# A change to a kernel

A Trainium2 kernel in Tile for eight cores. Each change is traced through the code before it is run; then its result is given, and at the end why.

## The inputs

From the reference program:

~~~python
D_MODEL = 1024
BATCH = 1
SEQ = 512
DEPTH = 1
CHUNK = 64
GDN_HEADS = 4
GDN_DK = 128
GDN_DV = 128
CONV_W = 4
GLA_HEADS = 4
GLA_DK = 64
GLA_DV = 128
GLA_RANK = 16
GLA_NORMALIZER = 16.0
HGRN_HEADS = 4
HGRN_EXPAND = 128
HGRN_DV = 128
LB_FLOOR = 1e-30
N_EXPERTS = 16
N_GROUPS = 4
EXPERTS_PER_GROUP = N_EXPERTS // N_GROUPS
TOP_K = 2
D_FF = 256
ALPHA = (2.0 * DEPTH) ** 0.25
BETA = (8.0 * DEPTH) ** -0.25
LN_EPS = 1e-5
RMS_EPS = 1e-6
GDN_QK = GDN_HEADS * GDN_DK
GDN_V = GDN_HEADS * GDN_DV
GLA_QK = GLA_HEADS * GLA_DK
GLA_V = GLA_HEADS * GLA_DV
HGRN_QK = HGRN_HEADS * HGRN_EXPAND
HGRN_V = HGRN_HEADS * HGRN_DV
SPLIT_SIZES = (GDN_QK, GDN_QK, GDN_V, GDN_HEADS, GDN_HEADS, GDN_V,
               GLA_QK, GLA_QK, GLA_V, GLA_RANK, GLA_V,
               HGRN_QK, HGRN_QK, HGRN_V, HGRN_V,
               D_MODEL, D_MODEL, D_MODEL)
SPLIT_POINTS = tuple(int(v) for v in np.cumsum(SPLIT_SIZES)[:-1])
IN_WIDTH = int(sum(SPLIT_SIZES))
~~~

The reference program's inputs, by name, type and shape, before any split over the cores:

~~~text
x: bfloat16 [1, 512, 1024]
ln0_g: bfloat16 [1024]
ln0_b: bfloat16 [1024]
w_in: bfloat16 [1, 1024, 8728]
gdn_conv: bfloat16 [1, 4, 1536]
gdn_a_log: bfloat16 [1, 4]
gdn_dt_bias: bfloat16 [1, 4]
gdn_norm: bfloat16 [1, 128]
gla_w2: bfloat16 [1, 16, 256]
gla_b2: bfloat16 [1, 256]
gla_norm: bfloat16 [1, 128]
hgrn_lb_logits: bfloat16 [1, 512]
hgrn_norm: bfloat16 [1, 128]
w_br_a: bfloat16 [1, 512, 1024]
w_br_b: bfloat16 [1, 512, 1024]
w_br_c: bfloat16 [1, 512, 1024]
w_out: bfloat16 [1, 1024, 1024]
ln1_g: bfloat16 [1, 1024]
ln1_b: bfloat16 [1, 1024]
w_router: bfloat16 [1024, 16]
router_bias: bfloat16 [16]
w_gate: bfloat16 [1, 16, 1024, 256]
w_up: bfloat16 [1, 16, 1024, 256]
w_down: bfloat16 [1, 16, 256, 1024]
ln2_g: bfloat16 [1, 1024]
ln2_b: bfloat16 [1, 1024]
~~~

## The kernel

This version passes the check below. Parts that the changes do not touch are left out, as marked.

~~~python
from contextlib import contextmanager
import numpy as np
import ml_dtypes
import concourse.bass as bass
from concourse import mybir
BF = mybir.dt.bfloat16
F32 = mybir.dt.float32
ACTF = mybir.ActivationFunctionType
OP = mybir.AluOpType
AX = mybir.AxisListType
ALL = ("core_a", "core_b", "hbm")
G8 = [list(range(8))]
ALPHA = 2.0 ** 0.25
LN_EPS = 1e-5
RMS_EPS = 1e-6
LB_FLOOR = 1e-30
DIAG_CLAMP = 38.0
A_Q, A_K, A_V, A_BETA, A_DT, A_G = 0, 512, 1024, 1536, 1540, 1544
B_Q, B_K, B_V, B_LR, B_G = 2056, 2312, 2568, 3080, 3096
C_Q, C_F, C_I, C_G, M_A = 3608, 4120, 4632, 5144, 5656
def input_shard_spec():
    return {"x": (None, ALL, None), "w_gate": (None, ALL, None, None),
            "w_up": (None, ALL, None, None), "w_down": (None, ALL, None, None)}
def _bf(a):
    return np.asarray(a, dtype=np.float32).astype(ml_dtypes.bfloat16)
def _masks():
    j = np.arange(128)[:, None]
    i = np.arange(128)[None, :]
    ident = (i == j)
    strict = (i > j)
# ... lines 31 to 33 left out
    for s in (16, 32, 64, 128):
        offs.append((i // s == j // s) & (j % s < s // 2) & (i % s >= s // 2))
    d16 = (i >= j) & (i // 16 == j // 16)
    selr = np.zeros((128, 4, 64))
# ... lines 38 to 42 left out
def kernel(tc, ins, outs):
# ... lines 44 to 48 left out
    def enter(c):
        ctx.append(c)
        return c.__enter__()
    P = enter(tc.sbuf_pool(name="sb", bufs=1))
    psum = {}
    pools = [P]
    def sb(shape, dt, name, tag=None):
        return pools[-1].tile(shape, dt, name=name, tag=tag or name)
    def pg(shape, name, dt=F32):
        return psum["g"].tile(shape, dt, name=name, tag="g")
    def pp(shape, name, dt=F32):
        return psum["p"].tile(shape, dt, name=name, tag="p")
    def pq(shape, name, dt=F32):
        return psum["q"].tile(shape, dt, name=name, tag="q")
    @contextmanager
    def scratch(name, g, p, q):
        with tc.sbuf_pool(name="sb" + name, bufs=1) as own, tc.psum_pool(name="pg" + name, bufs=g) as g_, \
                tc.psum_pool(name="pp" + name, bufs=p) as p_, tc.psum_pool(name="pq" + name, bufs=q) as q_:
            pools.append(own)
            psum.update(g=g_, p=p_, q=q_)
            yield
            pools.pop()
    V, S_, T, GP = nc.vector, nc.scalar, nc.tensor, nc.gpsimd
    NOSYNC = mybir.DependencyInfo(mybir.DependencyClass.NoSync, mybir.DependencyReason.DATA)
    SYNC = mybir.DependencyInfo(mybir.DependencyClass.Sync, mybir.DependencyReason.DATA)
    phases = [[] for _ in range(8)]
    heads = {}
    def restart():
        for n in range(8):
            phases[n] = []
        heads.clear()
    def act(out, in_, func, bias=0.0, scale=1.0, ph=1, **kw):
        r = S_.activation(out, in_, func, bias=bias, scale=scale, **kw)
        if ph in heads:
            tc.add_manual_dep(r.ins, heads[ph], NOSYNC, reason="act table order")
        elif ph:
            for n in phases[ph - 1]:
                tc.add_manual_dep(r.ins, n, NOSYNC, reason="act table order")
        phases[ph].append(r.ins.name)
        return r
    def table(name, ph):
        r = S_.preload_act_table_set(name)
        if ph:
            for n in phases[ph - 1]:
                tc.add_manual_dep(r.ins, n, NOSYNC, reason="act table order")
        phases[ph].append(r.ins.name)
        heads[ph] = r.ins.name
    NM = 8
    mk = nc.inline_tensor(_masks(), name="masks")
    id_d = nc.inline_tensor(_bf(np.eye(128)), name="identity")
    selE_d = nc.inline_tensor(_bf(np.repeat(np.eye(16)[:, :, None], 128, axis=2)), name="selE")
    pi = np.arange(128)
    comb = 0.5 * (pi[:, None] % 64 == pi[None, :] % 64)
    triu_d = nc.inline_tensor(np.concatenate([np.triu(np.ones((128, 128))), comb], axis=1).astype(np.float32), name="triu")
    resets = np.ones((128, 512), np.float32)
# ... lines 104 to 107 left out
    S_.dma_start(out=xs[:], in_=ins["x"][0])
    identb_t = sb([128, 128], BF, "identb")
    identb = identb_t[:]
    S_.dma_start(out=identb, in_=id_d[:])
    ln0g = sb([128, 8], BF, "ln0g")
    ln0b = sb([128, 8], BF, "ln0b")
# ... lines 114 to 122 left out
    def M(n):
        return masks[:, n * 128:(n + 1) * 128]
    maskS, m8T, m8, off16, off32, off64, off128, d16 = [M(n) for n in range(NM)]
    selr = masks[:, NM * 128:].rearrange("p (t o) -> p t o", t=4)
    def bc4(m, n=4):
        return m.unsqueeze(1).to_broadcast([128, n, 128])
    snd = sb([128, 6, 512], BF, "snd")
    with tc.psum_pool(name="ppL", bufs=1) as pl:
# ... lines 131 to 133 left out
        ps_wm = pl.tile([128, 512], F32, name="ps_wm", tag="w")
        for _ in range(11):
# ... lines 136 to 146 left out
        def bnstats(x_t, n, name):
            st = sb([64, 2, 6], F32, name + "st")
            for u in range(2):
                V.bn_stats(st[:, u, :], x_t[:, u * 512:(u + 1) * 512])
            mv = sb([64, 2], F32, name + "mv")
            V.bn_aggr(mv[:], st[:])
            return mv
# ... lines 154 to 163 left out
        identf = sb([128, 128], F32, "identf")
        V.tensor_copy(identf[:], identb)
        hTm = P.tile([128, 8, 64], BF, name="hTm", tag="hTm")
        pt0 = pp([128, 8, 64], "pt0", BF)
        for k in range(8):
            T.transpose(pt0[:, k, :], xn0[:, k * 128:(k + 1) * 128], identb[0:64, 0:64])
        for k in range(8):
            if k % 4 < 2:
                V.tensor_scalar(hTm[:, k, :], pt0[:, k, :], g0f[:, k:k + 1], b0f[:, k:k + 1], OP.mult, OP.add)
            else:
                hTm_w = act(hTm[:, k, :], pt0[:, k, :], ACTF.Identity, bias=b0f[:, k:k + 1], scale=g0f[:, k:k + 1], ph=0)
        def after_h(r):
            tc.add_manual_dep(r.ins, hTm_w.ins.name, SYNC, reason="exchange first")
            return r
    hT = sb([128, 8, 8, 64], BF, "hT")
    with tc.collective(replica_groups=G8, shared_outs=[hT[:]], sems=2) as cc:
        for i_ in range(2):
            half = hT[:, :, 4 * i_:4 * i_ + 4, :].rearrange("p r k t -> p r (k t)")
            inc = cc.remote_dma_broadcast_einops(half, hTm[:, 4 * i_:4 * i_ + 4, :].rearrange("p k t -> p (k t)"),
                                                 remote_sem=cc.sems[i_], repeat="R p f -> S p R f")
            cc.wait_inc(cc.sems[i_], inc, acquire=[half])
# ... lines 185 to 217 left out
    def arm_gdn():
        h = pid % 4
        restart()
        W = sb([128, 8, 898], BF, "Wg")
        L_AQ, L_AV, L_AG, L_M, L_BD = 0, 128, 256, 384, 896
# ... lines 223 to 225 left out
        def ldw(loc, off, n):
            return sp.dma_start(out=W[:, :, loc:loc + n], in_=w[:, :, off])
# ... lines 228 to 247 left out
        def proj(ps, loc, ks_, wt_=W):
            for k in ks_:
                T.matmul(ps[:], wt_[:, k, loc:loc + 128], hT[:, :, k, :], start=k == 0, stop=k == 7)
        tg = sb([128, 512], F32, "tg")
        def filler():
            ps_gt = pq([128, 512], "ps_gt")
            for k in range(8):
                proj(ps_gt, L_AG, [k])
# ... lines 256 to 258 left out
            for j in range(4):
                ps_m = pq([128, 512], "ps_m%d" % j)
                for k in range(8):
                    proj(ps_m, L_M + 128 * j, [k])
# ... lines 263 to 268 left out
        def fill(n):
            for _ in range(n):
                next(fillers, None)
        def dwk(u):
            for k in range(4):
                V.tensor_scalar(dw[:, u, k, :], identb, cwf[:, u, k:k + 1], None, OP.mult)
        def convm(u):
            ps_cv = pg([128, 4, 128], "ps_cv%d" % u)
            for c in range(4):
                for k in range(4):
                    T.matmul(ps_cv[:, c, :], xs_[u][:, c * 128 + k:c * 128 + k + 128], dw[:, u, k, :], start=k == 0, stop=k == 3)
            return ps_cv
        def silu2(u, ps_cv):
            th = sb([128, 4, 128], F32, "th%d" % u)
            act(th[:], ps_cv[:], ACTF.Tanh, scale=0.5)
            V.scalar_tensor_tensor(kq2[:, 4 * u:4 * u + 4, :] if u < 2 else v2[:], th[:], 1.0, ps_cv[:], OP.add, OP.mult)
        def bk(t_):
            return t_.unsqueeze(2).to_broadcast([128, 4, 128])
        with tc.manual_schedule(engines={mybir.EngineType.PE, mybir.EngineType.DVE, mybir.EngineType.Activation, mybir.EngineType.Pool}):
            ps_wg = pq([128, 512], "ps_wg")
            for _ in range(16):
                T.matmul(ps_wg[:], wz[:, 0:128], wz[:], start=True, stop=True)
# ... lines 291 to 295 left out
            dwk(0)
            ps_bd = pp([128, 4, 2], "ps_bd")
            ps_k = pg([128, 512], "ps_k")
            def bdm(hk):
                for k in range(4 * hk, 4 * hk + 4):
                    for r in range(8):
                        T.matmul(ps_bd[64 * (r % 2):64 * (r % 2) + 64, r // 2, :], hT[:, r, k, :], W[:, k, L_BD:L_BD + 2],
                                 start=k == 0 and r < 2, stop=k == 7, skip_group_check=True)
# ... lines 304 to 311 left out
            zt = sb([128, 4], F32, "zt")
            V.tensor_scalar(zt[:], bd[:, :, 1], al[:, 1:2], None, OP.add)
            za = sb([128, 4], F32, "za")
            act(za[:], zt[:], ACTF.Abs, ph=0)
# ... lines 316 to 320 left out
            cv_k = convm(0)
            V.tensor_scalar(beta[:], beta[:], 1.0, None, OP.add)
            V.reciprocal(beta[:], beta[:])
            V.scalar_tensor_tensor(za[:], zt[:], 0.0, za[:], OP.max, OP.add)
            gdec = sb([128, 4], F32, "gdec")
            V.tensor_scalar(gdec[:], za[:], expA[:], -1.0, OP.mult, OP.mult)
            ps_c = pp([128, 8], "ps_c")
            T.matmul(ps_c[:, 0:4], triu[:, 0:128], gdec[:], start=True, stop=True)
            T.matmul(ps_c[:, 4:8], ones_f[:], gdec[:], start=True, stop=True)
# ... lines 330 to 333 left out
            for c in range(4):
                V.tensor_scalar(dg[:, c, :], identf[:], cum[:, c:c + 1], None, OP.mult)
            ecum = sb([128, 4], F32, "ecum")
            elast = sb([128, 4], F32, "elast")
# ... lines 338 to 351 left out
            V.reduce_sum(ss[:, 0:4], sq[:, 0:4, :], axis=AX.X)
            V.tensor_scalar(ss[:, 0:4], ss[:, 0:4], 4 * RMS_EPS, None, OP.add)
            GP.tensor_tensor(ss[:, 0:4], ss[:, 0:4], nhalf[:, 0:4], OP.pow)
            cv_q = convm(1)
            ps_v = pp([128, 512], "ps_v")
            proj(ps_v, L_AV, range(8))
            dd = dg
# ... lines 359 to 366 left out
            for c in range(4):
                V.tensor_scalar(kn[:, c, :], kq2[:, c, :], ss[:, c:c + 1], None, OP.mult)
            V.scalar_tensor_tensor(sc[:, 1, :], ss[:, 0:4], -1.0, beta[:], OP.mult, OP.mult)
            for c in range(4):
                V.tensor_scalar(knb[:, c, :], kq2[:, c, :], sc[:, 1, c:c + 1], None, OP.mult)
            def transp4(src, pt):
                for c in range(4):
                    T.transpose(pt[:, c, :], src[:, c, :], identb)
                return pt
            th1 = sb([128, 4, 128], F32, "th1")
# ... lines 377 to 388 left out
            for c in range(4):
                T.matmul(ps_A[:, c, :], knT[:, c, :], knbT[:, c, :], start=True, stop=True)
            def hal(name, tag=None):
                return [sb([128, 2, 128], BF, name + str(u), (tag or name) + str(u))[:] for u in range(2)]
            def mmh(name, *terms):
                ps = pg([128, 2, 128], name)
                for c in range(2):
                    for i, (l, r) in enumerate(terms):
                        lt = l if l is identb else l[:, c, :]
                        rt = r if r is identb else r[:, c, :]
                        T.matmul(ps[:, c, :], lt, rt, start=i == 0, stop=i == len(terms) - 1)
                return ps
            idb2 = identb.unsqueeze(1).to_broadcast([128, 2, 128])
            Pm, PT, PTI, P2, P2T, IP4 = [hal(n) for n in ("Pm", "PT", "PTI", "P2", "P2T", "IP4")]
            X = [hal("X%d" % l, "X%d_" % (l % 2)) for l in range(4)]
            XT = [hal("XT%d" % l, "XT%d_" % (l % 2)) for l in range(5)]
            YT = hal("YT")
            Yl = [hal("Yl%d" % l, "Yl%d_" % (l % 2)) for l in range(4)]
            NT = sb([128, 4, 128], BF, "NT")
# ... lines 408 to 415 left out
            for u in range(2):
                pt_ = pg([128, 2, 128], "pt_P%d" % u, BF)
                for c in range(2):
                    T.transpose(pt_[:, c, :], PT[u][:, c, :], identb)
                S_.copy(Pm[u], pt_[:])
                GP.tensor_tensor(PTI[u], PT[u], idb2, OP.add)
            fill(1)
            noff, noff_t = [], []
            for l, m in enumerate((off16, off32, off64, off128)):
                t_ = sb([128, 4, 128], BF, "noff%d" % l)
                noff_t.append(t_)
                noff.append([t_[:, 0:2, :], t_[:, 2:4, :]])
                if l == 0:
                    GP.tensor_tensor(t_[:], NT[:], bc4(m), OP.mult)
# ... lines 430 to 438 left out
            for u in range(2):
                p2 = mmh("ps_p4", (P2T[u], P2[u]), (identb, identb))
                p1 = mmh("ps_yt", (P2[u], PT[u]), (identb, P2T[u]))
                S_.copy(IP4[u], p2[:])
                V.tensor_tensor(YT[u], p1[:], PTI[u], OP.add)
            cv_v = convm(2)
            for c in range(2, 4):
                act(sq[:, 4 + c, :], kq2[:, 4 + c, :], ACTF.Square, accum_out=ss[:, 4 + c:5 + c])
            V.tensor_scalar(ss[:, 4:8], ss[:, 4:8], 4 * RMS_EPS, None, OP.add)
            for u in range(2):
                p1 = mmh("ps_x", (YT[u], IP4[u]))
                p2 = mmh("ps_xt", (IP4[u], YT[u]))
                S_.copy(X[0][u], p1[:])
# ... lines 452 to 460 left out
            for l in range(4):
                if l == 2:
                    pt_qn = transp4(qn, pp([128, 4, 128], "pt_qn", BF))
                    ps_Q = pp([128, 4, 128], "ps_Q")
                for u in range(2):
                    py = mmh("ps_yl%d" % l, (noff[l][u], X[l][u]))
# ... lines 467 to 473 left out
                if l < 3:
                    for u in range(2):
                        p1 = mmh("ps_xn%d" % l, (XT[l][u], Yl[l][u]), (identb, X[l][u]))
                        S_.copy(X[l + 1][u], p1[:])
                for u in range(2):
                    p2 = mmh("ps_xtn%d" % l, (Yl[l][u], XT[l][u]))
                    V.tensor_tensor(XT[l + 1][u], p2[:], XT[l][u], OP.add)
                if l == 0:
                    V.tensor_scalar(ss[:, 4:8], ss[:, 4:8], 128.0 ** -0.5, None, OP.mult)
                    for c in range(4):
                        V.tensor_scalar(qn[:, c, :], kq2[:, 4 + c, :], ss[:, 4 + c:5 + c], None, OP.mult)
                    GP.tensor_tensor(decI[:], dec[:], bc4(identb), OP.add)
                    V.tensor_scalar(sc[:, 0, :], beta[:], 0.5, None, OP.mult)
                    V.scalar_tensor_tensor(sc[:, 2, :], sc[:, 1, :], -1.0, ecum[:], OP.mult, OP.mult)
                    V.tensor_tensor(sc[:, 3, :], ss[:, 0:4], ektl[:], OP.mult)
# ... lines 489 to 492 left out
                if l == 2:
                    for c in range(4):
                        V.tensor_scalar(vb[:, c, :], v2[:, c, :], sc[:, 0, c:c + 1], None, OP.mult)
                if l == 2:
                    for c in range(4):
# ... lines 498 to 506 left out
            MT = sb([128, 4, 128], BF, "MT")
            GT = sb([128, 4, 128], BF, "GT")
            Sg = sb([128, 4, 128], BF, "Sg")
            def w_(c):
                T.matmul(ps_w[:, c, :], XTf[c], kbe[:, c, :], start=True, stop=True)
            def u_(c):
                T.matmul(ps_u[:, c, :], XTf[c], vb[:, c, :], start=True, stop=True)
# ... lines 514 to 534 left out
            for c in (1, 2, 3):
                T.matmul(ps_G[:, c, :], wt[:, c, :], atT[:, c, :], start=True, stop=True)
            ps_oA = pp([128, 4, 128], "ps_oA")
            fill(1)
            def o_(c):
                T.matmul(ps_oA[:, c, :], ut[:, c, :], atT[:, c, :], start=True, stop=c == 0)
                if c:
                    T.matmul(ps_oA[:, c, :], Sg[:, c, :], GT[:, c, :], start=False, stop=True)
            def Sc_(c):
                ps_Sc = pg([128, 128], "ps_S%d" % c)
                T.matmul(ps_Sc[:], ks[:, c, :], ut[:, c, :], start=True, stop=False)
                T.matmul(ps_Sc[:], MT[:, c, :], Sg[:, c, :], start=False, stop=True)
                V.tensor_copy(Sg[:, c + 1, :], ps_Sc[:])
# ... lines 548 to 561 left out
    def arm_hg():
        h = pid % 4
        restart()
        W = sb([128, 8, 1168], BF, "Wh")
        L_CF, L_LR, L_BQ, L_BK, L_TOK, L_CQ, L_CG, L_BG, L_M = 0, 128, 144, 208, 272, 528, 656, 784, 912
# ... lines 567 to 572 left out
        def ldw(loc, off, n):
            return sp.dma_start(out=W[:, :, loc:loc + n], in_=w[:, :, off])
# ... lines 575 to 594 left out
        def projT(ps, loc, m, wt_=W):
            for k in range(8):
                T.matmul(ps, wt_[:, k, loc:loc + m], hT[:, :, k, :], start=k == 0, stop=k == 7)
# ... lines 598 to 602 left out
        lbm = sb([128, 4], F32, "lbm")
        V.tensor_scalar(lbm[:, 0:1], lb[:, 0:1], LB_FLOOR, None, OP.max)
        V.tensor_scalar(lbm[:, 1:2], lb[:, 0:1], -1.0, 1.0, OP.mult, OP.add)
        qsc = 0.5 * 128.0 ** -0.5
        V.tensor_scalar(lbm[:, 2:3], lb[:, 0:1], qsc, -qsc, OP.mult, OP.add)
        V.tensor_scalar(lbm[:, 3:4], lb[:, 0:1], -qsc, qsc, OP.mult, OP.add)
        ps_f = pp([128, 512], "ps_f")
        projT(ps_f[:], 0, 128, W1)
        Ef = sb([128, 512], F32, "early5")
        act(Ef[:], ps_f[:], ACTF.Exp, scale=-1.0, ph=0)
        V.tensor_scalar(Ef[:], Ef[:], 1e19, None, OP.min)
        L1 = sb([128, 512], F32, "early6")
        sigf = sb([128, 512], F32, "early7")
# ... lines 616 to 618 left out
        act(lgf[:], sigf[:], ACTF.Ln, bias=lbm[:, 0:1], scale=lbm[:, 1:2], ph=0)
        ps_lr = pp([16, 512], "ps_lr")
        projT(ps_lr[:], L_LR, 16)
        lrT = sb([16, 512], BF, "lrT")
        S_.copy(lrT[:], ps_lr[:])
        b2f = sb([128, 1], F32, "b2f")
        V.tensor_copy(b2f[:], b2[:])
        ps_l = pp([128, 256], "ps_l")
        for u in range(2):
            T.matmul(ps_l[64 * u:64 * u + 64, :], w2[:], lrT[:, 256 * u:256 * u + 256], start=True, stop=True)
# ... lines 629 to 639 left out
        for x_ in range(2):
            ps_ti = pq([128, 512], "ps_ti%d" % x_)
            projT(ps_ti[:], L_TOK + 128 * x_, 128)
            vT = sb([128, 512], BF, "vT%d" % x_)
            S_.copy(vT[:], ps_ti[:])
            ps_t = pp([128, 4, 128], "ps_t%d" % x_, BF)
            for c in range(4):
                T.transpose(ps_t[:, c, :], vT[:, c * 128:(c + 1) * 128], identb)
            V.tensor_copy(vtok[:, x_], ps_t[:])
        def diag_attn(nm, width, lg, lscale, qb, kb, vcol, stacked, z6, slot):
            n = width
            EN = V if stacked else GP
# ... lines 652 to 654 left out
            D = sb([128, n], F32, nm + "D16")
# ... lines 656 to 666 left out
            for li, sz in enumerate((128, 64, 32)):
                ko, qo = z6[:, 2 * li, :], z6[:, 2 * li + 1, :]
                hf = sz // 2
                Dl = sb([128, n], F32, nm + "Dl%d" % sz)
                cb = cumt[:].rearrange("p (b s) -> p b s", s=sz)
                db = Dl[:].rearrange("p (b s) -> p b s", s=sz)
                nb = n // sz
                mid = cb[:, :, hf - 1:hf].to_broadcast([128, nb, hf])
                EN.tensor_tensor(db[:, :, 0:hf], mid, cb[:, :, 0:hf], OP.subtract)
                EN.tensor_tensor(db[:, :, hf:sz], cb[:, :, hf:sz], mid, OP.subtract)
                el = sb([128, n], BF, nm + "el%d" % sz)
                act(el[:], Dl[:], ACTF.Exp, scale=lscale)
                eb = el[:].rearrange("p (b s) -> p b s", s=sz)
                V.tensor_tensor(ko.rearrange("p (b s) -> p b s", s=sz)[:, :, 0:hf], eb[:, :, 0:hf],
                                kb[:].rearrange("p (b s) -> p b s", s=sz)[:, :, 0:hf], OP.mult)
                V.tensor_tensor(qo.rearrange("p (b s) -> p b s", s=sz)[:, :, hf:sz], eb[:, :, hf:sz],
                                qb[:].rearrange("p (b s) -> p b s", s=sz)[:, :, hf:sz], OP.mult)
                kos.append(ko)
                qos.append(qo)
            eq = sb([128, n], BF, nm+"eq")
            act(eq[:], cumt[:], ACTF.Exp, scale=lscale)
# ... lines 688 to 697 left out
            def sl(t_, c, a=0, b=128):
                if stacked:
                    return t_[64 * (c // 2):64 * (c // 2) + 64, (c % 2) * 128 + a:(c % 2) * 128 + b]
                return t_[:, c * 128 + a:c * 128 + b]
# ... lines 702 to 704 left out
            for u, cs in enumerate(groups):
                ps_D = pp([128, ng, 128], nm + "psD%d" % u)
                ps_O = pp([128, ng, 128], nm + "psO%d" % u)
                for i, c in enumerate(cs):
                    T.matmul(ps_D[:, i, :], sl(en, c), sl(ep, c), start=True, stop=True)
                for i, c in enumerate(cs):
                    T.matmul(ps_O[:, i, :], sl(kos[0], c), sl(qos[0], c), start=True, stop=False, skip_group_check=True)
                    for b in range(2):
                        T.matmul(ps_O[64 * b:64 * b + 64, i, 64 * b:64 * b + 64], sl(kos[1], c, 64 * b, 64 * b + 64),
                                 sl(qos[1], c, 64 * b, 64 * b + 64), start=False, stop=False, skip_group_check=True)
                    for b in range(4):
                        T.matmul(ps_O[32 * b:32 * b + 32, i, 32 * b:32 * b + 32], sl(kos[2], c, 32 * b, 32 * b + 32),
                                 sl(qos[2], c, 32 * b, 32 * b + 32), start=False, stop=b == 3, skip_group_check=True)
                Au = At[:, cs[0]:cs[0] + ng, :]
                V.tensor_tensor(Au, ps_D[:], bc4(d16, ng), OP.mult)
                V.tensor_tensor(Au, ps_O[:], Au, OP.add)
            dk = 64 if stacked else 128
            pt_k = pp([128, 4, dk], nm + "ptk", BF)
            kst = sb([128, 4, dk], BF, nm + "kst")
            if stacked:
                for u in range(2):
                    T.transpose(pt_k[:, 2 * u:2 * u + 2, :].rearrange("p a b -> p (a b)"), ek[:, u * 128:(u + 1) * 128], identb)
                S_.copy(kst[:].rearrange("p (hh cc) d -> p cc hh d", hh=2), pt_k[:].rearrange("p (cc hh) d -> p cc hh d", cc=2))
            else:
                for c in range(4):
                    T.transpose(pt_k[:, c, :], ek[:, c * 128:(c + 1) * 128], identb)
                S_.copy(kst[:], pt_k[:])
            vv = vtok[:, vcol]
            ps_U = pp([128, 3, 128], nm + "psU")
            Sf = sb([128, 4, 128], F32, nm + "Sf")
            Sb = sb([128, 4, 128], BF, nm + "Sb")
            def part(c):
                return slice(64 * (c // 2), 64 * (c // 2) + 64) if stacked else slice(0, 128)
            for c in range(3):
                T.matmul(ps_U[part(c), c, :], kst[:, c, :], vv[:, c, :], start=True, stop=True)
            V.tensor_copy(Sb[part(1), 1, :], ps_U[part(0), 0, :])
            V.tensor_copy(Sf[part(0), 1, :], ps_U[part(0), 0, :])
            for c in (1, 2):
                dlc = dl[part(c), (c % 2 if stacked else c):(c % 2 if stacked else c) + 1]
                V.scalar_tensor_tensor(Sf[part(c), c + 1, :], Sf[part(c), c, :], dlc, ps_U[part(c), c, :], OP.mult, OP.add)
                V.tensor_copy(Sb[part(c + 1), c + 1, :], Sf[part(c), c + 1, :])
                if stacked and c == 1:
                    V.tensor_copy(Sf[part(2), 2, :], Sf[part(1), 2, :])
            for u, cs in enumerate(groups):
                ps_o = pp([128, ng, 128], nm + "pso%d" % u)
                for i, c in enumerate(cs):
                    T.matmul(ps_o[:, i, :], vv[:, c, :], At[:, c, :], start=True, stop=c == 0)
                    if c:
                        T.matmul(ps_o[:, i, :], Sb[part(c), c, :], sl(qi, c), start=False, stop=True)
                S_.copy(snd[:, slot, cs[0] * 128:(cs[0] + ng) * 128], ps_o[:].rearrange("p c i -> p (c i)"))
        ps_cq = pq([128, 512], "ps_cq")
        projT(ps_cq[:], L_CQ, 128)
        thq = sb([128, 512], F32, "thq")
        act(thq[:], ps_cq[:], ACTF.Tanh, scale=0.5)
        cqb = sb([128, 512], BF, "cqb")
        V.scalar_tensor_tensor(cqb[:], thq[:], 1.0, ps_cq[:], OP.add, OP.mult)
        kcb = sb([128, 512], BF, "kcb")
        GP.tensor_scalar(kcb[:], sigf[:], lbm[:, 2:3], lbm[:, 3:4], OP.mult, OP.add)
        diag_attn("c", 512, lgf, 1.0, cqb, kcb, 0, False, zc, 0)
        ps_bq = pq([128, 256], "ps_bq")
        ps_bk = pq([128, 256], "ps_bk")
        for ps, loc in ((ps_bq, L_BQ), (ps_bk, L_BK)):
            for u in range(2):
                for k in range(8):
                    T.matmul(ps[64 * u:64 * u + 64, :], W[:, k, loc:loc + 64], hT[:, 4 * u:4 * u + 4, k, :], start=k == 0, stop=k == 7)
        bqb = sb([128, 256], BF, "bqb")
        bkb = sb([128, 256], BF, "bkb")
        S_.mul(bqb[:], ps_bq[:], 0.125)
        S_.copy(bkb[:], ps_bk[:])
        diag_attn("b", 256, la, 1.0 / 16.0, bqb, bkb, 1, True, zb, 2)
        for u, loc in enumerate((L_CG, L_BG)):
            ps_gt = pq([128, 512], "ps_gt%d" % u)
            projT(ps_gt[:], loc, 128)
            tg = sb([128, 512], F32, "tg%d" % u)
            act(tg[:], ps_gt[:], ACTF.Tanh, scale=0.5)
            V.scalar_tensor_tensor(snd[:, 1 + 2 * u, :], tg[:], 1.0, ps_gt[:], OP.add, OP.mult)
        for j in range(2):
            ps_m = pq([128, 512], "ps_m%d" % j)
            projT(ps_m[:], L_M + 128 * j, 128)
            act(snd[:, 4 + j, :], ps_m[:], ACTF.Tanh, scale=0.5)
        load2()
    with tc.If(sel_arm < 4) as cmp:
        with scratch("G", 5, 1, 2):
            arm_gdn()
    with cmp.Else():
        with scratch("H", 1, 4, 3):
            arm_hg()
    tc.no_sync_barrier()
    tc_scr = scratch("T", 4, 2, 2)
    enter(tc_scr)
    rcv = sb([128, 8, 6, 64], BF, "rcv")
    with tc.collective(replica_groups=G8, shared_outs=[rcv[:]], sems=3) as cc:
        for i_, slots in enumerate(((0, 2), (1, 3), (4, 5))):
            inc = 0
            for j in slots:
                inc += cc.remote_dma_broadcast_einops(rcv[:, :, j, :], snd[:, j, :].rearrange("p (s t) -> p s t", s=8),
                                                      remote_sem=cc.sems[i_], rearrange="R p S t -> S p R t")
            cc.wait_inc(cc.sems[i_], inc, acquire=[rcv[:, :, j, :] for j in slots])
    restart()
    table("natural_log_exp_and_others", 2)
    GP.tensor_scalar(gnh[:], gn[:], 0.25 / ALPHA, None, OP.mult)
    ones_b = sb([128, 128], BF, "ones_b")
    GP.memset(ones_b[:], 1.0)
    yb = sb([128, 8, 64], BF, "yb")
    with tc.manual_schedule(engines={mybir.EngineType.PE, mybir.EngineType.DVE, mybir.EngineType.Activation}):
        sq = sb([128, 12, 64], BF, "sq3")
        rr = sb([128, 12, 64], BF, "rr3")
        z = sb([128, 12, 64], BF, "z3")
        lr_ = sb([128, 12, 64], F32, "lnr")
        ps_wa = pq([128, 512], "ps_wa")
        for _ in range(9):
            T.matmul(ps_wa[:], identb, hTm[:].rearrange("p k t -> p (k t)"), start=True, stop=True)
        grp = [(slice(0, 4), slice(0, 4), 0), (slice(4, 8), slice(4, 8), 0), (slice(8, 12), slice(4, 8), 2)]
        ps_s = []
        for x_, (o, r, sl) in enumerate(grp):
            sq_w = V.tensor_tensor(sq[:, o, :], rcv[:, r, sl, :], rcv[:, r, sl, :], OP.mult)
            if x_ < 2:
                r_ = sp.dma_start(out=wd[:, 2 * x_:2 * x_ + 2, :], in_=ins["w_down"][0, x_].rearrange("(f p) n -> p f n", p=128))
                tc.add_manual_dep(r_.ins, sq_w.ins.name, SYNC, reason="exchange first")
            ps_s.append((pp if x_ < 2 else pq)([128, 4, 64], "ps_s%d" % x_))
            T.matmul(ps_s[x_][:], ones_b[:], sq[:, o, :], start=True, stop=True)
        def ln_(x_):
            act(lr_[:, grp[x_][0], :], ps_s[x_][:], ACTF.Ln, bias=epsr[:], scale=1.0 / 128.0, ph=2)
        def ex_(x_):
            act(rr[:, grp[x_][0], :], lr_[:, grp[x_][0], :], ACTF.Exp, scale=-0.5, ph=2)
        ln_(0)
        ex_(0)
        ln_(1)
        ln_(2)
        ex_(1)
        ex_(2)
        for x_, (o, r, sl) in enumerate(grp):
            V.scalar_tensor_tensor(z[:, o, :], rcv[:, r, sl, :], gnh[:, x_:x_ + 1], rcv[:, r, sl + 1, :], OP.mult, OP.mult)
        for x_, (o, r, sl) in enumerate(grp):
            V.tensor_tensor(z[:, o, :], z[:, o, :], rr[:, o, :], OP.mult)
        acc = None
        for x_ in range(3):
            yx = sb([128, 8, 64], F32, "yx%d" % x_) if x_ < 2 else yb
            tmp = yx if x_ == 0 else sb([128, 8, 64], F32, "ytmp%d" % x_)
            for u in range(2):
                ps_b = pg([128, 4, 64], "ps_b%d%d" % (x_, u))
                for dc in range(4):
                    for f in range(4):
                        T.matmul(ps_b[:, dc, :], wbr[:, x_, f, (4 * u + dc) * 128:(4 * u + dc + 1) * 128], z[:, 4 * x_ + f, :], start=f == 0, stop=f == 3)
                q = slice(4 * u, 4 * u + 4)
                if x_ == 1:
                    V.scalar_tensor_tensor(tmp[:, q, :].rearrange("p (r j) t -> p r j t", j=2), rcv[:, 4 + 2 * u:6 + 2 * u, 4:6, :], 1.0,
                                           ps_b[:].rearrange("p (r j) t -> p r j t", j=2), OP.add, OP.mult)
                else:
                    V.scalar_tensor_tensor(tmp[:, q, :], rcv[:, x_ + u, 2:6, :], 1.0, ps_b[:], OP.add, OP.mult)
                if x_:
                    (GP if x_ == 1 else V).tensor_tensor(yx[:, q, :], tmp[:, q, :], acc[:, q, :], OP.add)
            acc = yx
        ps_x1 = pp([128, 512], "ps_x1")
        for u in range(2):
            for kk in range(4):
                T.matmul(ps_x1[64 * u:64 * u + 64, kk * 128:(kk + 1) * 128], hTm[:, 4 * u + kk, :], identb, start=kk == 0, stop=False, skip_group_check=True)
        for k in range(8):
            for u in range(2):
                T.matmul(ps_x1[64 * u:64 * u + 64, :], yb[:, k, :], wo[:, k, u * 512:(u + 1) * 512], start=False, stop=k == 7, skip_group_check=True)
        def ln_stats(ps_x, name, ph):
            st = sb([128, 6], F32, name + "st")
            V.bn_stats(st[:], ps_x[:])
            mv = sb([128, 2], F32, name + "mv")
            V.bn_aggr(mv[:], st[:])
            V.scalar_tensor_tensor(mv[:, 1:2], mv[:, 0:1], mv[:, 0:1], mv[:, 1:2], OP.mult, OP.add)
            ps_m = pp([128, 2], name + "psm")
            T.matmul(ps_m[:], triu[:, 128:256], mv[:], start=True, stop=True)
            mo = sb([128, 3], F32, name + "mo")
            V.tensor_copy(mo[:, 0:2], ps_m[:])
            V.scalar_tensor_tensor(mo[:, 2:3], mo[:, 0:1], mo[:, 0:1], mo[:, 1:2], OP.mult, OP.subtract)
            act(mo[:, 2:3], mo[:, 2:3], ACTF.Ln, bias=epsa[:], scale=-1.0, ph=ph)
            act(mo[:, 2:3], mo[:, 2:3], ACTF.Exp, scale=-0.5, ph=ph)
            return mo
        mo1 = ln_stats(ps_x1, "ln1", 2)
        table("exp_and_others", 3)
        xn1 = sb([128, 512], BF, "xn1")
        V.tensor_scalar(xn1[:], ps_x1[:], mo1[:, 0:1], mo1[:, 2:3], OP.subtract, OP.mult)
        l1f = sb([128, 2, 8], F32, "l1f")
        V.tensor_copy(l1f[:], ln1c[:])
        pt1 = pp([128, 4, 128], "pt1", BF)
        for kk in range(4):
            T.transpose(pt1[:, kk, :], xn1[:, kk * 128:(kk + 1) * 128], identb)
        h1m = sb([128, 2, 8, 32], BF, "h1m")
        pt1v = pt1[:].rearrange("p kk (u hf t) -> p hf u kk t", u=2, hf=2)
        h1T = wbr[:, 0].rearrange("p f n -> p (f n)").rearrange("p (hf r k t) -> p hf r k t", hf=2, r=8, k=8)
        cAll = sb([16, 8, 64], BF, "cAll")
        for hf in range(2):
            a_ = sb([128, 2, 4, 32], F32, "aff1%d" % hf)
            V.tensor_tensor(a_[:], pt1v[:, hf], l1f[:, 0, :].rearrange("p (u kk) -> p u kk", u=2).unsqueeze(3).to_broadcast([128, 2, 4, 32]), OP.mult)
            V.tensor_tensor(h1m[:, hf], a_[:].rearrange("p u kk t -> p (u kk) t"), l1f[:, 1, :].unsqueeze(2).to_broadcast([128, 8, 32]), OP.add)
        cb = sb([128, 2, 8, 64], BF, "cb")
        hm = sb([128, 4, 4, 8, 16], BF, "hm")
        rY = [wbr[:, 1, t, :] for t in range(4)]
        sY = [wbr[:, 2, t, :] for t in range(4)]
        def gu_mm(hf, j):
            e, f = j // 2, j % 2
            p1 = pg([128, 8, 32], "ps_1%d%d" % (hf, j))
            p2 = pg([128, 8, 32], "ps_2%d%d" % (hf, j))
            for k in range(8):
                T.matmul(p1[:], wg[:, e, k, f * 128:(f + 1) * 128], h1T[:, hf, :, k, :], start=k == 0, stop=k == 7)
            for k in range(8):
                T.matmul(p2[:], wu[:, e, k, f * 128:(f + 1) * 128], h1T[:, hf, :, k, :], start=k == 0, stop=k == 7)
            return p1, p2
        def gu_act(hf, j, p1, p2):
            e = j // 2
            tt = sb([128, 8, 32], F32, "mt%d" % (j % 2))
            act(tt[:], p1[:], ACTF.Tanh, scale=0.5, ph=3)
            sg = sb([128, 8, 32], BF, "ms%d" % (j % 2))
            V.scalar_tensor_tensor(sg[:], tt[:], 1.0, p1[:], OP.add, OP.mult)
            hr = sb([128, 8, 32], BF, "mh%d" % (j % 2))
            V.tensor_tensor(hr[:], sg[:], p2[:], OP.mult)
            def scale():
                V.tensor_tensor(hm[:, j, 2 * hf:2 * hf + 2].rearrange("p t r q -> p r t q"), hr[:].rearrange("p r (t q) -> p r t q", t=2),
                                cb[:, e, :, 32 * hf:32 * hf + 32].rearrange("p r (t q) -> p r t q", t=2), OP.mult)
            return scale
        def combine_cast():
            for e in range(2):
                ps_cb = pq([128, 512], "ps_cb%d" % e)
                T.matmul(ps_cb[:], selE[:, e, :], cAll[:].rearrange("p r t -> p (r t)"), start=True, stop=True)
                S_.copy(cb[:, e].rearrange("p r t -> p (r t)"), ps_cb[:])
        def down(t):
            for u in range(2):
                ps_y = pp([128, 512], "ps_y%d%d" % (t, u))
                for j in range(4):
                    T.matmul(ps_y[:], hm[:, j, t].rearrange("p r q -> p (r q)"), wd[:, j, u * 512:(u + 1) * 512], start=j == 0, stop=j == 3)
                (S_.copy if u == 0 else V.tensor_copy)(sY[t][:, u * 512:(u + 1) * 512], ps_y[:])
        def sum_res():
            for u in range(2):
                for kk in range(4):
                    for hf in range(2):
                        T.matmul(ps_x2[64 * u + 32 * hf:64 * u + 32 * hf + 32, kk * 128:(kk + 1) * 128], h1m[:, hf, 4 * u + kk, :], identb,
                                 start=kk == 0, stop=False, skip_group_check=True)
        def sum_in(t):
            for u in range(2):
                T.matmul(ps_x2[64 * u:64 * u + 64, :], selr[:, t, :], rY[t][:, u * 512:(u + 1) * 512], start=False, stop=t == 3, skip_group_check=True)
        with tc.collective(replica_groups=G8, shared_outs=[h1T, cAll[:]], sems=3) as cc:
            for hf in range(2):
                inc = cc.remote_dma_broadcast_einops(h1T[:, hf].rearrange("p r k t -> p r (k t)"), h1m[:, hf].rearrange("p k t -> p (k t)"),
                                                     remote_sem=cc.sems[hf], repeat="R p f -> S p R f")
                cc.wait_inc(cc.sems[hf], inc, acquire=[h1T[:, hf]])
            ps_r = pp([64, 16], "ps_r")
            for hf in range(2):
                for k in range(8):
                    T.matmul(ps_r[32 * hf:32 * hf + 32, :], h1m[:, hf, k, :], wr[:, k, :], start=k == 0, stop=k == 7, skip_group_check=True)
            scs = sb([64, 16], F32, "scs")
            act(scs[:], ps_r[:], ACTF.Tanh, scale=0.5, ph=3)
            V.tensor_scalar(scs[:], scs[:], 0.5, 0.5, OP.mult, OP.add)
            sel = sb([64, 4, 4], F32, "sel")
            V.tensor_tensor(sel[:].rearrange("p a b -> p (a b)"), scs[:], rb[:], OP.add)
            mx = sb([64, 4, 2], F32, "mx")
            mn = sb([64, 4, 2], F32, "mn")
            V.tensor_tensor(mx[:], sel[:, :, 0:2], sel[:, :, 2:4], OP.max)
            V.tensor_tensor(mn[:], sel[:, :, 0:2], sel[:, :, 2:4], OP.min)
            t4 = sb([64, 5, 4], F32, "t4")
            V.tensor_tensor(t4[:, 0, :], mx[:, :, 0], mx[:, :, 1], OP.max)
            V.tensor_tensor(t4[:, 1, :], mx[:, :, 0], mx[:, :, 1], OP.min)
            V.tensor_tensor(t4[:, 2, :], mn[:, :, 0], mn[:, :, 1], OP.max)
            V.tensor_tensor(t4[:, 1, :], t4[:, 1, :], t4[:, 2, :], OP.max)
            V.tensor_tensor(t4[:, 3, :], t4[:, 0, :], t4[:, 1, :], OP.add)
            gm = sb([64, 1], F32, "gm")
            V.reduce_max(gm[:], t4[:, 3, :], axis=AX.X)
            V.tensor_scalar(t4[:, 4, :], t4[:, 3, :], gm[:], None, OP.is_ge)
            emask = sb([64, 4, 4], F32, "emask")
            V.tensor_tensor(emask[:], sel[:], t4[:, 1, :].unsqueeze(2).to_broadcast([64, 4, 4]), OP.is_ge)
            V.tensor_tensor(emask[:], emask[:], t4[:, 4, :].unsqueeze(2).to_broadcast([64, 4, 4]), OP.mult)
            cmb = sb([64, 16], F32, "cmb")
            V.tensor_tensor(cmb[:], emask[:].rearrange("p a b -> p (a b)"), scs[:], OP.mult)
            wsum = sb([64, 1], F32, "wsum")
            V.reduce_sum(wsum[:], cmb[:], axis=AX.X)
            V.reciprocal(wsum[:], wsum[:])
            cmbb = sb([64, 16], BF, "cmbb")
            V.tensor_scalar(cmbb[:], cmb[:], wsum[:], 0.5 / ALPHA, OP.mult, OP.mult)
            ps_w2 = pp([128, 512], "ps_warm")
            for _ in range(4):
                T.matmul(ps_w2[:], xn1[:, 0:128], xn1[:], start=True, stop=True)
            pend = [gu_mm(0, 0)]
            pt_c = pp([16, 64], "pt_c", BF)
            T.transpose(pt_c[:], cmbb[:], identb[0:64, 0:64])
            cmT = sb([16, 64], BF, "cmT")
            V.tensor_copy(cmT[:], pt_c[:])
            inc = cc.remote_dma_broadcast_einops(cAll[:], cmT[:], remote_sem=cc.sems[2], repeat="R p f -> S p R f")
            cc.wait_inc(cc.sems[2], inc, acquire=[cAll[:]])
        pend.append(gu_mm(0, 1))
        sc0 = gu_act(0, 0, *pend[0])
        sc1 = gu_act(0, 1, *pend[1])
        pend.append(gu_mm(0, 2))
        combine_cast()
        ps_x2 = pq([128, 512], "ps_x2")
        sc0()
        sc1()
        pend.append(gu_mm(0, 3))
        gu_act(0, 2, *pend[2])()
        sum_res()
        gu_act(0, 3, *pend[3])()
        with tc.collective(replica_groups=G8, shared_outs=[wbr[:, 1]], sems=4) as cc:
            def piece(t):
                down(t)
                inc = cc.remote_dma_broadcast_einops(rY[t], sY[t], remote_sem=cc.sems[t], rearrange="R (S p) c -> S (R p) c")
                cc.wait_inc(cc.sems[t], inc, acquire=[rY[t]])
            pend = [gu_mm(1, 0)]
            piece(0)
            gu_act(1, 0, *pend[0])()
            piece(1)
            for j in range(1, 4):
                pend.append(gu_mm(1, j))
                gu_act(1, j, *pend[j])()
                if j > 1:
                    sum_in(j - 2)
            table("natural_log_exp_and_others", 4)
            piece(2)
            piece(3)
            sum_in(2)
            sum_in(3)
        mo2 = ln_stats(ps_x2, "ln2", 4)
        xg = sb([128, 512], F32, "xg")
        fin = sb([128, 2, 256], BF, "fin")
        fv = wo[:, 0:4, :].rearrange("p a b -> p (a b)").rearrange("p (q r n) -> p q r n", q=2, r=8)
        for q in range(2):
            V.scalar_tensor_tensor(xg[:, 256 * q:256 * q + 256], ps_x2[:, 256 * q:256 * q + 256], mo2[:, 0:1], ln2r[:, 0, 256 * q:256 * q + 256], OP.subtract, OP.mult)
        with tc.collective(replica_groups=G8, shared_outs=[fv], sems=2) as cc:
            for q in range(2):
                V.scalar_tensor_tensor(fin[:, q, :], xg[:, 256 * q:256 * q + 256], mo2[:, 2:3], ln2r[:, 1, 256 * q:256 * q + 256], OP.mult, OP.add)
                inc = cc.remote_dma_broadcast_einops(fv[:, q], fin[:, q, :], remote_sem=cc.sems[q], repeat="R p f -> S p R f")
                cc.wait_inc(cc.sems[q], inc, acquire=[fv[:, q]])
        for q in range(2):
            for u in range(2):
                (sp if u == 0 else S_).dma_start(out=outs[0][0].rearrange("(r t) (u q n) -> u q t r n", r=8, u=2, q=2)[u, q], in_=fv[64 * u:64 * u + 64, q])
    for c in reversed(ctx):
        c.__exit__(None, None, None)
~~~

## The check

Each version is built for the chip and then run in the instruction-level simulator with its race detector on. The run must end, and the outputs must be finite and agree with the reference within bounds. A version can fail by a data race, a semaphore race, a deadlock, NaN or inf, wrong values, a read of memory that it has not written, or a refusal by the build. The simulator fills memory that was never written with NaN and refuses most reads of bytes that still belong to an earlier tile. Tile gives a tile its slot at its first write; tiles of one tag take their slots in the order in which the code first writes them, while other ready work may be reordered; a deadlock over slots is found when the kernel is built.

## Change 1, to the kernel above

~~~diff
--- before.py
+++ after.py
@@ -862,7 +862,11 @@
         for k in range(8):
             for u in range(2):
                 T.matmul(ps_x1[64 * u:64 * u + 64, :], yb[:, k, :], wo[:, k, u * 512:(u + 1) * 512], start=False, stop=k == 7, skip_group_check=True)
-        def ln_stats(ps_x, name, ph):
+        ps_w1 = pp([128, 512], "ps_w1")
+        def warm(n):
+            for _ in range(n):
+                T.matmul(ps_w1[:], identb, hTm[:].rearrange("p k t -> p (k t)"), start=True, stop=True)
+        def ln_stats(ps_x, name, ph, warm_=None):
             st = sb([128, 6], F32, name + "st")
             V.bn_stats(st[:], ps_x[:])
             mv = sb([128, 2], F32, name + "mv")
@@ -870,13 +874,16 @@
             V.scalar_tensor_tensor(mv[:, 1:2], mv[:, 0:1], mv[:, 0:1], mv[:, 1:2], OP.mult, OP.add)
             ps_m = pp([128, 2], name + "psm")
             T.matmul(ps_m[:], triu[:, 128:256], mv[:], start=True, stop=True)
+            if warm_ is not None:
+                warm_()
             mo = sb([128, 3], F32, name + "mo")
             V.tensor_copy(mo[:, 0:2], ps_m[:])
             V.scalar_tensor_tensor(mo[:, 2:3], mo[:, 0:1], mo[:, 0:1], mo[:, 1:2], OP.mult, OP.subtract)
             act(mo[:, 2:3], mo[:, 2:3], ACTF.Ln, bias=epsa[:], scale=-1.0, ph=ph)
             act(mo[:, 2:3], mo[:, 2:3], ACTF.Exp, scale=-0.5, ph=ph)
             return mo
-        mo1 = ln_stats(ps_x1, "ln1", 2)
+        warm(5)
+        mo1 = ln_stats(ps_x1, "ln1", 2, lambda: warm(7))
         table("exp_and_others", 3)
         xn1 = sb([128, 512], BF, "xn1")
         V.tensor_scalar(xn1[:], ps_x1[:], mo1[:, 0:1], mo1[:, 2:3], OP.subtract, OP.mult)
@@ -885,6 +892,7 @@
         pt1 = pp([128, 4, 128], "pt1", BF)
         for kk in range(4):
             T.transpose(pt1[:, kk, :], xn1[:, kk * 128:(kk + 1) * 128], identb)
+        warm(3)
         h1m = sb([128, 2, 8, 32], BF, "h1m")
         pt1v = pt1[:].rearrange("p kk (u hf t) -> p hf u kk t", u=2, hf=2)
         h1T = wbr[:, 0].rearrange("p f n -> p (f n)").rearrange("p (hf r k t) -> p hf r k t", hf=2, r=8, k=8)
@@ -897,12 +905,14 @@
         hm = sb([128, 4, 4, 8, 16], BF, "hm")
         rY = [wbr[:, 1, t, :] for t in range(4)]
         sY = [wbr[:, 2, t, :] for t in range(4)]
-        def gu_mm(hf, j):
+        def gu_mm(hf, j, mid=None):
             e, f = j // 2, j % 2
             p1 = pg([128, 8, 32], "ps_1%d%d" % (hf, j))
             p2 = pg([128, 8, 32], "ps_2%d%d" % (hf, j))
             for k in range(8):
                 T.matmul(p1[:], wg[:, e, k, f * 128:(f + 1) * 128], h1T[:, hf, :, k, :], start=k == 0, stop=k == 7)
+            if mid is not None:
+                mid()
             for k in range(8):
                 T.matmul(p2[:], wu[:, e, k, f * 128:(f + 1) * 128], h1T[:, hf, :, k, :], start=k == 0, stop=k == 7)
             return p1, p2
@@ -975,17 +985,14 @@
             V.reciprocal(wsum[:], wsum[:])
             cmbb = sb([64, 16], BF, "cmbb")
             V.tensor_scalar(cmbb[:], cmb[:], wsum[:], 0.5 / ALPHA, OP.mult, OP.mult)
-            ps_w2 = pp([128, 512], "ps_warm")
-            for _ in range(4):
-                T.matmul(ps_w2[:], xn1[:, 0:128], xn1[:], start=True, stop=True)
+            warm(5)
+            pt_c = pp([16, 64], "pt_c", BF)
             pend = [gu_mm(0, 0)]
-            pt_c = pp([16, 64], "pt_c", BF)
-            T.transpose(pt_c[:], cmbb[:], identb[0:64, 0:64])
+            pend.append(gu_mm(0, 1, lambda: T.transpose(pt_c[:], cmbb[:], identb[0:64, 0:64])))
             cmT = sb([16, 64], BF, "cmT")
             V.tensor_copy(cmT[:], pt_c[:])
             inc = cc.remote_dma_broadcast_einops(cAll[:], cmT[:], remote_sem=cc.sems[2], repeat="R p f -> S p R f")
             cc.wait_inc(cc.sems[2], inc, acquire=[cAll[:]])
-        pend.append(gu_mm(0, 1))
         sc0 = gu_act(0, 0, *pend[0])
         sc1 = gu_act(0, 1, *pend[1])
         pend.append(gu_mm(0, 2))
~~~

### Trace

1. The diff, hunk by hunk.
 - Hunk 1: a new tile `ps_w1 = pp([128, 512], "ps_w1")`, pool tag "p", F32. A helper `warm(n)` issues n matmuls into it from `identb` and `hTm`. `ln_stats` gains a parameter `warm_`.
 - Hunk 2: inside `ln_stats`, `warm_()` runs after the `ps_m` matmul. `warm(5)` is called before `ln_stats`, and `warm(7)` goes in as the lambda for "ln1".
 - Hunk 3: `warm(3)` after the four `pt1` transposes.
 - Hunk 4: `gu_mm` gains `mid`, called between its two groups of eight matmuls.
 - Hunk 5: `ps_w2` (tag "p") and its four matmuls are removed and `warm(5)` stands in their place. `pt_c` is now made before `gu_mm(0, 0)`. `gu_mm(0, 1)` moves into the collective, with the `pt_c` transpose as its `mid`.

2. Operands of `warm`. `identb` is [128, 128] BF in SBUF and is loaded by `S_.dma_start(out=identb, in_=id_d[:])`. `hTm` is [128, 8, 64] BF; its eight columns are written by the `V.tensor_scalar` and `act` lines before the first exchange. Rearranged it is [128, 512], and the output is 512 fp32 = 2048 bytes. The Trainium skill's PSUM page gives 2 KiB per bank as the limit of one matmul output, so the matmul is legal. The passing code already feeds the same two operands to `ps_wa`, and both are written well before that. `hTm` comes from pool `P`, whose exit is at the end of the kernel. No later line shown writes it, so no value changes.

3. Which bank does `ps_w1` take? The tail runs under `tc_scr = scratch("T", 4, 2, 2)`. Its signature is `scratch(name, g, p, q)`, so g has 4 slots, p has 2 and q has 2: eight banks, all of PSUM. `pp` always uses `tag="p"`, so every `pp` tile of the tail competes for two slots.

 Before the change, tag "p" is first written in this order:
 - `ps_s0`, `ps_s1` (the grp loop, `x_ < 2`)
 - `ps_x1`
 - `ln1psm`
 - `pt1`
 - `ps_r`
 - `ps_warm`
 - `pt_c`
 - the `ps_y` tiles, later `ln2psm`

 After the change the order is `ps_s0`, `ps_s1`, `ps_x1`, `ps_w1`, `ln1psm`, `pt1`, `ps_r`, `pt_c`, and so on.

4. Lifetimes before the change, as a baseline. `ps_s0` and `ps_s1` are freed by `ln_(0)` and `ln_(1)`. `ps_x1` takes one slot. `ln1psm` takes the other, freed by `V.tensor_copy(mo[:, 0:2], ps_m[:])`. `pt1` can take that slot, and `ps_x1` is freed by the `xn1` line. The two slots are enough: at most `ps_x1` and one other tile are live.

5. Lifetimes after the change.
 - `ps_x1` is first written by the `hTm`/`identb` matmuls with `start=kk == 0`. Its last reader is `V.tensor_scalar(xn1[:], ps_x1[:], mo1[:, 0:1], mo1[:, 2:3], OP.subtract, OP.mult)`.
 - `ps_w1` is first written by `warm(5)`, ahead of `ln_stats`. It comes from one `tile()` call, so it is one tile. Its accessors are warm(5), warm(7), warm(3) and the last `warm(5)` inside the h1T collective: 5 + 7 + 3 + 5 = 20 matmuls. Its slot is released only after matmul 20.
 - `ln1psm` is first written by `T.matmul(ps_m[:], triu[:, 128:256], mv[:], start=True, stop=True)`. This stands after matmul 5 and before matmul 6 in code order.

6. Can `ln1psm` get a slot? Suppose `ps_x1` is in slot a and `ps_w1` in slot b. This can happen, since `ps_s0` and `ps_s1` are done once their `ln_` calls have run. `ln1psm` then needs a or b released.
 - Slot a needs the `xn1` line to run. That line reads `mo1`, whose columns 0 and 1 come from `V.tensor_copy(mo[:, 0:2], ps_m[:])` and whose column 2 comes from the Ln and Exp over the same values. All of these need the `ps_m` matmul, the very instruction that is waiting.
 - Slot b needs matmul 20. The tail is inside `tc.manual_schedule` with `mybir.EngineType.PE` in its set, so the PE stream follows the written order and matmul 6 stands behind the `ps_m` matmul.

 Both ways lead back to the `ps_m` matmul.

7. Could the dependency be softened? One question is whether the second `warm` counts as a fresh tile. The `warm` body holds no `pp` call; it closes over the one `ps_w1`, so it does not. Another is whether `ps_w1` could be first written after `ln1psm`. Tiles of one tag are first written in code order, and `warm(5)` precedes `mo1 = ln_stats(...)`. A third is that no engine reads `ps_w1`. A release depends on all accessors, writes included, so the lack of readers does not free it at matmul 5. Even a scheduler that hoisted warm matmuls could not move past the last `warm(5)` without also overtaking `pt1` and `ps_r`: `pt1` needs `xn1`, hence `ps_m`, and `ps_r` needs `h1m`, hence `pt1`. The cycle stays closed.

8. The remaining places, briefly. The g tag has 4 slots: `gu_mm(0, 0)` takes `ps_100` and `ps_200`, and `gu_mm(0, 1)` takes `ps_101` and `ps_201`, exactly four. `gu_mm(0, 2)` comes after `gu_act(0, 0)` and `gu_act(0, 1)`, which read and free them. That closes.

9. Is the transpose in the middle of `gu_mm(0, 1)` harmful to an accumulation? It writes `pt_c`, a tag "p" tile, while `ps_101` and `ps_201` are tag "g" tiles in other banks. The PSUM page limits the clearing of written-bits to the bank of the output, and at that point `ps_101` has had `stop=k == 7` anyway. No partial sum is lost.

10. The moved `gu_mm(0, 1)` reads `h1T[:, 0]`, the half acquired by the first `cc.wait_inc(cc.sems[hf], inc, acquire=[h1T[:, hf]])`, as `gu_mm(0, 0)` already did. The send of `cAll` now sits behind these matmuls on PE. Of what other cores send in this collective, they wait only on the first half of `h1T`, which every core sends from `h1m` before that point, so no cross-core cycle arises. Semaphore indices are unchanged.

11. Weighing. Operands, g slots and the exchange hold up. The tag "p" count does not: `ps_x1` and `ps_w1` fill both slots across the `ps_m` matmul, and each can be released only after it. This holds on every schedule allowed by the written order. The slot allocator should meet it while the kernel is built, before any simulated instruction. The forecast is a deadlock over slots at the first write of `ln1psm`.

Verdict before the run: it deadlocks (chance of passing: 3 in 100).

### Result

The version deadlocked.

~~~text
concourse.bass_interp.DeadlockException: Deadlock detected!
Tile ln1psm_1596 (needed by I-1597, InstMatmult from kernel.py::876) is waiting for a slot of tag 'p' of pool 'ppT' (bufs=2); all of that tag's slots are held by ps_w1_1585, ps_x1_1560.
If the tiles on a line above must be live at the same time, raise bufs= for their tag or give some of them another tag.
Core 0, ins I-1598, InstMatmult from kernel.py::868 deadlocked waiting for instruction I-1597, InstMatmult from kernel.py::876 to start in instruction I-1598
Core 0, ins I-1599, InstMatmult from kernel.py::868 deadlocked waiting for instruction I-1598, InstMatmult from kernel.py::868 to start in instruction I-1599
Core 0, ins I-1600, InstMatmult from kernel.py::868 deadlocked waiting for instruction I-1599, InstMatmult from kernel.py::868 to start in instruction I-1600
Core 0, ins I-1606, InstTensorCopy from kernel.py::880 deadlocked waiting for instruction I-1597, InstMatmult from kernel.py::876 to complete in instruction I-1606
Core 0, ins I-1607, InstTensorScalarPtr from kernel.py::881 deadlocked waiting for instruction I-1606, InstTensorCopy from kernel.py::880 to complete in instruction I-1607
Core 0, ins I-1608, InstActivation from kernel.py::81 deadlocked waiting for instruction I-1607, InstTensorS
~~~

## Trying a fix

Steps 5 and 6 found this fault. The message's `ln1psm_1596`, needed by I-1597 at kernel.py::876, finds both slots of tag 'p' in `ppT` held by `ps_w1_1585` and `ps_x1_1560`. The scratch tile needs a tag with a slot free throughout its life.

~~~diff
--- before.py
+++ after.py
@@ -863,5 +863,5 @@
             for u in range(2):
                 T.matmul(ps_x1[64 * u:64 * u + 64, :], yb[:, k, :], wo[:, k, u * 512:(u + 1) * 512], start=False, stop=k == 7, skip_group_check=True)
-        ps_w1 = pp([128, 512], "ps_w1")
+        ps_w1 = pq([128, 512], "ps_w1")
         def warm(n):
             for _ in range(n):
~~~

Tag "q" has two slots. `ps_wa` and `ps_s2` are finished before `ps_w1` needs one, and the last warm matmul precedes `ps_cb0`, `ps_cb1` and `ps_x2`. Tag "p" then has `ps_x1` with `ln1psm` or `pt1`, as before. PSUM stays at eight banks. The risk is a fault hidden behind the deadlock, in the moved `gu_mm(0, 1)` or the transpose inside it; the four "g" tiles of `gu_mm(0, 0)` and `gu_mm(0, 1)` fit, so this weighs little. Chance of passing: 93 in 100.

The patched version passed the check.

The run confirms that the patched version passes the check; it was not run on a chip. Moving `ps_w1` to "q" cures the fault with every hunk kept, at the price of one "q" slot held across the four calls, while no other "q" tile is wanted. "The scratch tile needs a tag with a slot free throughout its life" is true only of one shared tile; a fresh tile per call could have waited in "p".

## Why change 1 failed

A tile's release depends on all its accessors, writes included, so a tile that nothing reads still keeps its slot until its last matmul. That is Tile's rule for releases.

Before the change these lines were protected by the lack of any "p" tile first written between `ps_x1` and `ln1psm`. The old warm matmuls on `ps_warm` came after `ps_r`, when `xn1` had already read `ps_x1`.

On a chip. The build stops while the instructions are being ordered, so no program exists and nothing reaches a chip.

The trace in hindsight. Steps 5 and 6 decided it: one tile over 5 + 7 + 3 + 5 = 20 matmuls, with the `ps_m` matmul after the fifth, and PE bound to the written order. Step 3 holds too: its list matches the `pp` calls of the tail. Step 7 is false where it says that the cycle stays closed even for a scheduler that hoists warm matmuls. Those matmuls read only `identb` and `hTm`, so such a scheduler could run all 20 before the `ps_m` matmul and free the slot; overtaking `pt1` and `ps_r` breaks no dependency. Step 10 overstates the wait of the `cAll` send: the transpose stands between the two groups of `gu_mm(0, 1)`, so the send is behind the eight matmuls into `ps_101` but not behind the eight into `ps_201`. The forecast is unchanged, since PE may not be reordered here. The patched version passed with the hunks of steps 8 to 10 in place, so the four g slots, the transpose inside `gu_mm(0, 1)` and the moved send hold together under the check.

To carry over. When a change adds a tile or lengthens its life, list the tiles of its tag first written between its first and last access. Check that each can get a slot whose holder's last access does not itself wait, through data or through the order of an engine, for that first write.
